# A change to a kernel

A Trainium2 kernel in Tile for eight cores. Each change is traced through the code before it is run; then its result is given, and at the end why.

## The inputs

From the reference program:

~~~python
D_MODEL = 1024
BATCH = 1
SEQ = 1024
DEPTH = 1
N_HEADS = 8
HEAD_DIM = 64
N_KV_HEADS = 2
GROUP = N_HEADS // N_KV_HEADS
ATTN_WIDTH = N_HEADS * HEAD_DIM
KV_WIDTH = 2 * N_KV_HEADS * HEAD_DIM
N_NSA_BRANCHES = 3
CMP_BLOCK = 32
CMP_STRIDE = 16
CMP_HIDDEN = 64
SEL_BLOCK = 64
SEL_TOP_N = 16
WINDOW = 512
Q_BLOCK = 128
POOL_GROUPS = 4
POOL_GROUP_DIM = 128
POOL_WIDTH = POOL_GROUPS * POOL_GROUP_DIM
POOL_WINDOWS = (2, 4, 8, 16)
N_MIXERS = 2
D_FF = 4 * D_MODEL
IN_WIDTH = ATTN_WIDTH + N_NSA_BRANCHES * KV_WIDTH + N_NSA_BRANCHES * N_HEADS + POOL_WIDTH + N_MIXERS * D_MODEL
EPS = 1e-6
NEG = -1e30
FORCE = 1e6
kernel_name = "nsa_pool_gated_hybrid"
_drawn_inputs = setup_float32
def setup_float32(seed: int = 0) -> dict:
    key = jax.random.key(0)
    ks = jax.random.split(key, 16)
    def nrm(k, shape, fan_in):
        return jax.random.normal(k, shape, jnp.float32) * (fan_in ** -0.5)
    def gain(k, shape):
        return 1.0 + 0.02 * jax.random.normal(k, shape, jnp.float32)
    return {
        "x": jax.random.normal(ks[0], (BATCH, SEQ, D_MODEL), jnp.float32),
        "norm1_g": gain(ks[1], (DEPTH, D_MODEL)),
        "w_in": nrm(ks[2], (DEPTH, D_MODEL, IN_WIDTH), D_MODEL),
        "cmp_pe": 0.02 * jax.random.normal(ks[3], (DEPTH, 2, CMP_BLOCK, HEAD_DIM), jnp.float32),
        "cmp_w1": nrm(ks[4], (DEPTH, 2, CMP_BLOCK, HEAD_DIM, CMP_HIDDEN), CMP_BLOCK * HEAD_DIM),
        "cmp_w2": nrm(ks[5], (DEPTH, 2, CMP_HIDDEN, HEAD_DIM), CMP_HIDDEN),
        "w_attn_proj": nrm(ks[6], (DEPTH, ATTN_WIDTH, D_MODEL), ATTN_WIDTH),
        "w_pool": nrm(ks[7], (DEPTH, POOL_GROUPS, POOL_GROUP_DIM, POOL_GROUP_DIM), POOL_GROUP_DIM),
        "pool_scale": gain(ks[8], (DEPTH, POOL_WIDTH)),
        "w_pool_proj": nrm(ks[9], (DEPTH, POOL_WIDTH, D_MODEL), POOL_WIDTH),
        "w_out": nrm(ks[10], (DEPTH, D_MODEL, D_MODEL), D_MODEL),
        "norm2_g": gain(ks[11], (DEPTH, D_MODEL)),
        "w_ff1": nrm(ks[12], (DEPTH, D_MODEL, D_FF), D_MODEL),
        "w_ff2": nrm(ks[13], (DEPTH, D_FF, D_MODEL), D_FF),
        "final_g": gain(ks[14], (D_MODEL,)),
    }
def setup_float32(seed=0):
    import zlib
    import numpy as np
    out = dict(_drawn_inputs(seed))
    spreads = {}
    factors = {'norm1_g': 4.742,
     'cmp_pe': 200.0,
     'pool_scale': 18.338,
     'norm2_g': 13.312,
     'final_g': 23.653}
    for name, (base, spread) in spreads.items():
        noise = np.random.default_rng([zlib.crc32(name.encode()), seed]).standard_normal(out[name].shape)
        drawn = base * np.exp(spread * noise) if base else spread * noise
        out[name] = __import__('jax').numpy.asarray(drawn.astype(out[name].dtype))
    for name, factor in factors.items():
        out[name] = (out[name] * factor).astype(out[name].dtype)
    return out
def setup_inputs():
    return {k: jnp.asarray(v).astype(jnp.bfloat16) for k, v in setup_float32(0).items()}
~~~

## The kernel

This version passes the check below. Parts that the changes do not touch are left out, as marked.

~~~python
from concourse import mybir
import concourse.bass as bass
from concourse.kernels.custom_comms.operand import DstId, remote_transfer
from concourse.libnrt import (
    TRN2_NUM_CORES_PER_NODE as NODE,
    PhysicalAddress,
    get_dma_mask_from_physical,
    logical_to_physical_core_id,
)
BF = mybir.dt.bfloat16
F32 = mybir.dt.float32
ALU = mybir.AluOpType
ACT = mybir.ActivationFunctionType
AX = mybir.AxisListType
ALL = [list(range(8))]
NEGM = -1e30
def input_shard_spec():
    every = ("core_a", "core_b", "hbm")
    return {"x": (None, every, None), "cmp_w1": (None, None, every, None, None)}
def kernel(tc, ins, outs):
    nc = tc.nc
    x_d = ins["x"][0]
# ... lines 23 to 25 left out
    with ExitStack() as es:
# ... lines 27 to 34 left out
        def big():
            return pb.tile([128, 1024], F32, name="big")
        def mm1(dt=F32):
            if dt == BF:
                return pm.tile([128, 1024], BF, name="mm1")
            return pm.tile([128, 512], F32, name="mm1")
        def one(pool, name, dt=F32):
            return pool.tile([128, 1024 if dt == BF else 512], dt, name=name)
        chain = []
        gate = []
        def sync_dep(inst, on, why):
            tc.add_manual_dep(inst.ins, on.ins.name,
                              mybir.DependencyInfo(mybir.DependencyClass.Sync, mybir.DependencyReason.DATA),
                              reason=why)
        def load(out, in_, depth=4):
            i = nc.sync.dma_start(out=out, in_=in_)
            if len(chain) >= depth:
                sync_dep(i, chain[-depth], "load pacing")
            if gate:
                sync_dep(i, gate.pop(), "exchange first")
            chain.append(i)
            return i
# ... lines 57 to 60 left out
        zeros = sb.tile([128, 512], BF, name="zeros")
        nc.vector.memset(zeros[:], 0.0)
        warm = sb.tile([128, 1], F32, name="warm")
        nc.scalar.activation(warm[:], zeros[:, 0:1], ACT.Tanh)
        x_sb = sb.tile([128, 1024], BF, name="x_sb")
        nc.sync.dma_start(out=x_sb[:], in_=x_d)
        gv = sb.tile([20, 128], BF, name="gv")
        nc.sync.dma_start(out=gv[0:8, :], in_=ins["norm1_g"][0].rearrange("(a b) -> a b", b=128))
        wa = e1.tile([128, 8, 1408], BF, name="wa")
        for c0, c1 in ((768, 1152), (0, 256), (256, 512), (512, 768), (1152, 1408)):
# ... lines 71 to 73 left out
        grow = sb.tile([1, 1024], BF, name="grow")
        nc.sync.dma_start(out=grow[:], in_=ins["final_g"][:].unsqueeze(0))
        pe_sb = sb.tile([32, 2, 64], BF, name="pe_sb")
        nc.sync.dma_start(out=pe_sb[:], in_=ins["cmp_pe"][0].rearrange("b l d -> l b d"))
        wpi = sb.tile([128, 8, 408], BF, name="wpi")
        w1s = sb.tile([128, 4, 64], BF, name="w1s")
# ... lines 80 to 83 left out
        w1g = sb.tile([128, 8, 256], BF, name="w1g")
        w1 = w1g[:].rearrange("p r (l h) -> p (r l) h", h=64)
        w2 = sb.tile([128, 64], BF, name="w2")
        def keep_warm(n):
            t = one(pf, "fill")
            for _ in range(n):
                nc.tensor.matmul(t[:, 0:512], lhsT=zeros[:, 0:128], rhs=zeros[:], start=True, stop=True)
        keep_warm(4)
        ident = sb.tile([128, 128], BF, name="ident")
        ones = sb.tile([128, 128], BF, name="ones")
        mhalf = sb.tile([128, 1], F32, name="mhalf")
        ii = e1.tile([128, 8, 2], F32, name="ii")
        aug = e1.tile([128, 3, 8, 64], BF, name="aug")
        QKt = sb.tile([128, 8, 400], BF, name="QKt")
        QK = QKt[:, :, 0:384].rearrange("p r (a b) -> p r a b", a=3)
        KC = sb.tile([128, 64], BF, name="KC")
        Tsend = e1.tile([64, 8, 400], BF, name="Tsend")
        Ts = Tsend[:, :, 0:384].rearrange("p r (a b) -> p r a b", a=3)
        Csend = e1.tile([128, 8, 128], BF, name="Csend")
        Nsend = e1.tile([128, 8, 134], BF, name="Nsend")
        C = sb.tile([128, 8, 128], BF, name="C")
        N = sb.tile([128, 8, 134], BF, name="N")
# ... lines 106 to 126 left out
        WIN = (2, 4, 8, 16)
        rec = sb.tile([128, 16], F32, name="rec")
        for c in range(16):
            nc.gpsimd.memset(rec[:, c:c + 1], 1.0 / (c + 1))
        bhs = sb.tile([128, 4, 16], BF, name="bhs")
# ... lines 132 to 137 left out
        def aug_T(k):
            t = one(po, "ops", BF) if k == 2 else mm1(BF)
            tv = t[:].rearrange("p (a b) -> p a b", a=8)
            for j in range(8):
                nc.tensor.transpose(tv[64:128, j, :], aug[:, k, j, :], ident[:])
            augT.append(tv)
        aug_T(0)
        aug_T(1)
        gT = sb.tile([128, 20], F32, name="gT")
        sq = e1.tile([128, 1024], BF, name="sq_junk")
        ss = e1.tile([128, 2], F32, name="ss_n1")
# ... lines 149 to 151 left out
        rs1 = e1.tile([128, 1], F32, name="rs_n1")
# ... lines 153 to 156 left out
        xs = e1.tile([128, 1024], BF, name="xs_n1")
        nc.vector.tensor_scalar(xs[:], x_sb[:], rs1[:], None, op0=ALU.mult)
        hT = sb.tile([128, 8, 128], BF, name="hT_n1")
        tg = one(po, "ops", BF)
        nc.tensor.transpose(tg[:, 0:8], gv[0:8, :], ident[0:8, 0:8])
        ta = pb.tile([128, 2048], BF, name="big")[:, 0:640].rearrange("p (a b) -> p a b", a=5)
        tb = one(pf, "fill", BF)[:, 0:384].rearrange("p (a b) -> p a b", a=3)
        for k in range(8):
            nc.tensor.transpose(ta[:, k, :] if k < 5 else tb[:, k - 5, :], xs[:, k * 128:(k + 1) * 128], ident[:])
        aug_T(2)
        nc.vector.tensor_copy(gT[:, 0:8], tg[:, 0:8])
        nc.vector.tensor_tensor(hT[:, 0:5, :], ta, gT[:, 0:5].unsqueeze(2).to_broadcast([128, 5, 128]), op=ALU.mult)
        for k in range(5, 8):
            nc.scalar.activation(hT[:, k, :], tb[:, k - 5, :], ACT.Copy, scale=gT[:, k:k + 1])
        nc.vector.tensor_copy(QK[64:128, :, 2, :], augT[2][64:128])
        nc.gpsimd.memset(Nsend[:], 1.0)
        tri = sb.tile([128, 128], BF, name="tri")
        nc.gpsimd.affine_select(out=tri[:], in_=zeros[:, 0:128], pattern=[[-1, 128]], compare_op=ALU.is_ge,
                                fill=NEGM, base=0, channel_multiplier=1)
        edg = sb.tile([128, 128], BF, name="edg")
        nc.gpsimd.affine_select(out=edg[:], in_=zeros[:, 0:128], pattern=[[1, 128]], compare_op=ALU.is_gt,
                                fill=NEGM, base=0, channel_multiplier=-1)
        dsel = sb.tile([128, 8], BF, name="dsel")
# ... lines 180 to 188 left out
        QC = sb.tile([128, 1024], BF, name="QC")
# ... lines 190 to 193 left out
        VC = sb.tile([128, 65], BF, name="VC")
        nc.gpsimd.memset(VC[:, 64:65], 1.0)
        mx = [sb.tile([128, 2, 8], F32, name=f"mx{i}") for i in range(4)]
        for i in range(4):
            nc.gpsimd.memset(mx[i][:], 0.0)
        def proj_T(t, n, cols):
            for k in range(8):
                nc.tensor.matmul(t[:, n * 128:(n + 1) * 128], lhsT=cols(k), rhs=hT[:, k, :],
                                 start=(k == 0), stop=(k == 7))
            return t[:, n * 128:(n + 1) * 128]
        def put(g, out, in_):
            return (nc.scalar.copy if g else nc.vector.tensor_copy)(out, in_)
        def cols(c):
            return lambda k: wa[:, k, c:c + 128]
        gth = e1.tile([128, 24], F32, name="gth")
        def proj_V(br):
            t = one(po, "ops") if br else one(pf, "fill")
            c, n = ((896, 128), (1152, 152))[br]
            for k in range(8):
                nc.tensor.matmul(t[:, 0:n], lhsT=hT[:, k, :], rhs=wa[:, k, c:c + n], start=(k == 0), stop=(k == 7))
            if br:
                nc.scalar.activation(gth[:], t[:, 128:152], ACT.Tanh, scale=0.5)
            for g in range(2):
                put(br and not g, Nsend[:, 4 * g:4 * g + 4, br * 65:br * 65 + 64],
                    t[:, g * 64:(g + 1) * 64].unsqueeze(1).to_broadcast([128, 4, 64]))
        Kc = e1.tile([64, 2, 2, 128], BF, name="Kc")
# ... lines 220 to 226 left out
        for a in range(2):
# ... lines 228 to 232 left out
            for z in range(2):
                dst = Ts[:, 4 * a + z:4 * a + 4:2, 0, :]
                if z:
                    lastT = nc.scalar.activation(dst, tv[z * 64:z * 64 + 64], ACT.Copy, scale=0.125)
                else:
                    nc.vector.tensor_scalar(dst, tv[z * 64:z * 64 + 64], 0.125, None, op0=ALU.mult)
        proj_V(0)
        Cc = e1.tile([128, 2, 128], BF, name="Cc")
# ... lines 241 to 247 left out
        u = sb.tile([128, 512], BF, name="u")
# ... lines 249 to 252 left out
        fg = sb.tile([128, 1024], BF, name="fg")
        def gains():
            for q in range(2):
                t = one(po, "ops") if q else one(pf, "fill")
                nc.tensor.matmul(t[:], lhsT=ones[0:1, :], rhs=grow[:, q * 512:(q + 1) * 512], start=True, stop=True)
                nc.scalar.copy(fg[:, q * 512:(q + 1) * 512], t[:])
                yield
        t = mm1(BF)
        nc.tensor.transpose(t[:, 0:20], gv[:], ident[0:20, 0:20])
        nc.scalar.copy(gT[:, 8:20], t[:, 8:20])
        peT = sb.tile([128, 32], BF, name="peT")
        t = mm1(BF)
        nc.tensor.transpose(t[:, 0:32], pe_sb[:].rearrange("l b d -> l (b d)"), ident[0:32, 0:32])
        nc.scalar.copy(peT[:], t[:, 0:32])
        keep_warm(4)
        lastN = nc.vector.tensor_scalar(Nsend[:, :, 130:133], gth[:].rearrange("p (h b) -> p h b", b=3), 0.5, 0.5,
                                        op0=ALU.mult, op1=ALU.add)
        with tc.collective(replica_groups=ALL, shared_outs=[QKt[0:64], C[:], N[:], w1g[:]], sems=4) as cc:
            pat = "R p S f -> S p R f"
            cc.remote_dma_broadcast_einops(QKt[0:64], Tsend[:], remote_sem=cc.sems[2], rearrange=pat)
            cc.remote_dma_broadcast_einops(C[:], Csend[:], remote_sem=cc.sems[0], rearrange=pat)
            cc.remote_dma_broadcast_einops(N[:], Nsend[:], remote_sem=cc.sems[1], rearrange=pat)
            cc.remote_dma_broadcast_einops(w1g[:], w1s[:].rearrange("p a b -> p (a b)"), remote_sem=cc.sems[3],
                                           repeat="R p f -> S p R f")
            cc.wait_inc(cc.sems[2], 16, acquire=[QKt[0:64]])
            cc.wait_inc(cc.sems[0], 16, acquire=[C[:]])
            cc.wait_inc(cc.sems[1], 16, acquire=[N[:]])
            cc.wait_inc(cc.sems[3], 16, acquire=[w1g[:]])
        gate.append(lastC)
        pid = nc.sync.partition_id()
        load(wpi[:, 2:5, :], w_in_d[:, 2:5, 1408:1816], depth=9)
        load(wpi[:, 5:8, :], w_in_d[:, 5:8, 1408:1816], depth=9)
        gate.append(lastN)
        load(w2[:], ins["cmp_w2"][0].rearrange("b h e -> (b h) e"), depth=9)
        uall = sb.tile([128, 8, 64], BF, name="uall")
        us = sb.tile([128, 8, 64], BF, name="us")
        uh = sb.tile([128, 64], BF, name="uh")
        def u_proj():
# ... lines 291 to 301 left out
            nc.scalar.copy(uh[:], t[:, 0:64])
            with tc.collective(replica_groups=ALL, shared_outs=[uall[:]], sems=1) as cc:
                cc.remote_dma_broadcast_einops(uall[:], uh[:], remote_sem=cc.sems[0], repeat="R p f -> S p R f")
                cc.wait_inc(cc.sems[0], 16, acquire=[uall[:]])
        bms = sb.tile([128, 4, 128], BF, name="bms")
        for g, w in enumerate(WIN):
            nc.gpsimd.memset(bms[:, g, :], 1.0 / w)
            nc.gpsimd.affine_select(out=bms[:, g, :], in_=bms[:, g, :], pattern=[[-1, 128]],
# ... lines 310 to 312 left out
        two = sb.tile([128, 128], BF, name="two")
        nc.gpsimd.tensor_scalar(two[:], ident[:], 2.0, None, op0=ALU.mult)
        rat = sb.tile([128, 4, 16], F32, name="rat")
        nc.gpsimd.memset(rat[:], 0.0)
        self_ = sb.tile([128, 9], F32, name="self_")
        def select():
            for b in range(2):
                nc.gpsimd.tensor_copy(self_[b * 64:b * 64 + 64, :], QKt[0:64, 0, 385:394])
            for g, w in enumerate(WIN):
                nc.gpsimd.tensor_scalar(rat[:, g, 0:w], rec[:, 0:w], float(w), -1.0, op0=ALU.mult, op1=ALU.add)
            nc.gpsimd.tensor_scalar(rat[:], rat[:], self_[:, 8:9], 1.0, op0=ALU.mult, op1=ALU.add)
            nc.gpsimd.tensor_tensor(bms[:, :, 0:16], bms[:, :, 0:16], rat[:], op=ALU.mult)
            nc.gpsimd.tensor_tensor(bms[:], bms[:], ident[:].unsqueeze(1).to_broadcast([128, 4, 128]),
                                    op=ALU.subtract)
        def halo_sel():
            nc.gpsimd.tensor_tensor(us[:], uall[:], self_[:, 0:8].unsqueeze(2).to_broadcast([128, 8, 64]), op=ALU.mult)
        wpl = sb.tile([128, 4, 128], BF, name="wpl")
        wpp = sb.tile([128, 4, 1024], BF, name="wpp")
        wap = sb.tile([128, 4, 1024], BF, name="wap")
        wsel = sb.tile([128, 8, 256], BF, name="wsel")
# ... lines 333 to 337 left out
        Cp = [sb.tile([128, 1024], BF, name=f"Cp{z}") for z in range(2)]
        for z in range(2):
            nc.gpsimd.tensor_tensor(Cp[z][:].rearrange("p (c l) -> p c l", l=16),
                                    C[:].rearrange("p r t -> p (r t)").rearrange("p (c l) -> p c l", l=16),
                                    peT[:, z * 16:z * 16 + 16].unsqueeze(1).to_broadcast([128, 64, 16]), op=ALU.add)
        hall = wp.tile([128, 8, 1024], BF, name="wbig")
        with tc.collective(replica_groups=ALL, shared_outs=[hall[:]], sems=1) as cc:
            cc.remote_dma_broadcast_einops(hall[:], hT[:].rearrange("p a b -> p (a b)"), remote_sem=cc.sems[0],
                                           repeat="R p f -> S p R f")
            cc.wait_inc(cc.sems[0], 16, acquire=[hall[:]])
        for q in range(4):
            load(wap[:, q:q + 1, :], ins["w_attn_proj"][0].rearrange("(g c) d -> c g d", c=128)[:, q:q + 1, :])
        def load_big(src_fn, name="wbig"):
            w = wp.tile([128, 8, 1024], BF, name=name)
            for q in range(8):
                load(w[:, q:q + 1, :], src_fn(q))
            return w
# ... lines 355 to 358 left out
        wf2 = [wp.tile([128, 8, 1024], BF, name="wbig") for _ in range(4)]
        PC = ((0, 512), (512, 768), (768, 1024))
        for c0, c1 in PC:
            n = 1024 // (c1 - c0)
            for m in range(4):
                for q in range(8 // n):
                    load(wf2[m][:, q * n:(q + 1) * n, c0:c1], f2v[:, m * 8 + q * n:m * 8 + (q + 1) * n, c0:c1])
        e1s.close()
        e2s = es.enter_context(ExitStack())
        e2 = e2s.enter_context(tc.sbuf_pool(name="e2", bufs=1, reuse_waits="tile"))
        hg = e2.tile([128, 64], BF, name="hg")
        nc.vector.memset(hg[:, 63:64], 0.0)
        def compress():
# ... lines 372 to 377 left out
            hx = e2.tile([128, 64], F32, name="hx")
            nc.scalar.copy(hx[:, 0:63], t[:, 0:63])
            yield
            h2_ = e2.tile([128, 64], F32, name="h2_")
            nc.vector.tensor_tensor(h2_[:, 0:63], hx[:, 0:63], hx[:, 0:63], op=ALU.mult)
            nc.vector.tensor_scalar(h2_[:, 0:63], h2_[:, 0:63], 0.044715, 1.0, op0=ALU.mult, op1=ALU.add)
            nc.vector.tensor_tensor(h2_[:, 0:63], h2_[:, 0:63], hx[:, 0:63], op=ALU.mult)
            yield
            nc.scalar.activation(h2_[:, 0:63], h2_[:, 0:63], ACT.Tanh, scale=0.7978845608028654)
            yield
            nc.vector.scalar_tensor_tensor(hg[:, 0:63], h2_[:, 0:63], 1.0, hx[:, 0:63], op0=ALU.add, op1=ALU.mult)
            yield
            t = mm1()
            nc.tensor.matmul(t[0:64, 0:64], lhsT=w2[0:64, :], rhs=hg[0:64, :], start=True, stop=True)
            t2 = mm1()
            for z in range(2):
                nc.tensor.matmul(t2[z * 64:z * 64 + 64, 64:128], lhsT=hg[64:128, :], rhs=w2[64:128, :], start=True,
                                 stop=True)
            nc.scalar.activation(KC[0:64, :], t[0:64, 0:64], ACT.Copy, scale=0.5)
            nc.scalar.activation(VC[:, 0:64], t2[:, 64:128], ACT.Copy, scale=0.5)
            yield
        slope = sb.tile([128, 1], F32, name="slope")
        nc.vector.tensor_copy(slope[64:68, :], QKt[0:4, 0, 384:385])
        nc.vector.tensor_scalar(QK[64:68, :, 0, :], QK[64:68, :, 0, :], slope[64:68, :], None, op0=ALU.mult)
        KR = 128
        def q_cmp():
            nc.vector.tensor_copy(QC[0:64, :].rearrange("p (a b) -> p a b", a=8), QK[0:64, :, 0, :])
            nc.vector.tensor_scalar(KC[64:65, :], KC[64:65, :], slope[64:65, :], None, op0=ALU.mult)
        o_all = sb.tile([128, 8, 64], BF, name="o_all")
        ocw = e2.tile([128, 8, 64], F32, name="ocw")
        def cmp_attn():
            S = big()
# ... lines 410 to 413 left out
            mc = e2.tile([128, 8], F32, name="mc")
            nc.vector.tensor_reduce(mc[:], Sv, axis=AX.X, op=ALU.max)
            nc.vector.tensor_scalar(mc[:], mc[:], -1e20, None, op0=ALU.max)
            sc = e2.tile([128, 8, 64], F32, name="sc")
            nc.vector.tensor_tensor(sc[:], Sv, mc[:].unsqueeze(2).to_broadcast([128, 8, 64]), op=ALU.subtract)
            yield
            Pc = e2.tile([128, 512], BF, name="Pc")
# ... lines 421 to 423 left out
            for a in range(4):
                nc.tensor.transpose(t[:, a * 128:(a + 1) * 128], Pc[:, a * 128:(a + 1) * 128], ident[:])
            PcT = e2.tile([128, 4, 128], BF, name="PcT")
            nc.scalar.copy(PcT[:].rearrange("p a b -> p (a b)"), t[:, 0:512])
            yield
            ob = [big()[:, 0:512].rearrange("p (a b) -> p a b", a=4) for _ in range(2)]
            for i in range(8):
                z = i % 2
                nc.tensor.matmul(ob[z][:, i // 2, 0:65], lhsT=PcT[z * 64:z * 64 + 64, i // 2, :],
                                 rhs=VC[z * 64:z * 64 + 64, :], start=True, stop=True)
            rc = e2.tile([128, 8], F32, name="rc")
            for z in range(2):
                nc.vector.tensor_scalar(rc[:, z::2], ob[z][:, :, 64], 1e-30, None, op0=ALU.max)
            nc.vector.reciprocal(rc[:], rc[:])
            nc.vector.tensor_tensor(rc[:], rc[:], N[:, :, 130], op=ALU.mult)
            for z in range(2):
                nc.vector.tensor_tensor(ocw[:, z::2, :], ob[z][:, :, 0:64],
                                        rc[:, z::2].unsqueeze(2).to_broadcast([128, 4, 64]), op=ALU.mult)
        def max_pass(hf):
            for jj in range(2):
                i = hf * 2 + jj
                if i < 4:
                    S = big()
                    n = i + 1
                    for br in range(2):
                        o = br * 512
                        nc.tensor.matmul(S[:, o:o + n * 128], lhsT=QK[0:KR, i, 0, :], rhs=QK[0:KR, 0:n, 1 + br, :],
                                         start=True, stop=False)
                        nc.tensor.matmul(S[:, o + i * 128:o + n * 128], lhsT=ident[:], rhs=tri[:], start=False, stop=True)
                    nc.vector.tensor_reduce(mx[hf][:, :, i], S[:].rearrange("p (b f) -> p b f", b=2)[:, :, 0:n * 128],
                                            axis=AX.X, op=ALU.max)
                    if jj:
                        nm = sb.tile([128, 16], BF, name=f"nm{hf}")
# ... lines 457 to 460 left out
                for br in range(2):
                    k0 = 0 if br == 0 else max(0, i - 4)
                    S = big()
                    n = i + 1 - k0
                    for c0 in range(0, n, 4):
                        cn = min(4, n - c0)
                        last = c0 + cn == n
                        edge = br == 1 and c0 == 0 and i >= 4
                        nc.tensor.matmul(S[:, c0 * 128:(c0 + cn) * 128], lhsT=QK[0:KR, i, 0, :],
                                         rhs=QK[0:KR, k0 + c0:k0 + c0 + cn, 1 + br, :], start=True,
                                         stop=not (last or edge))
                        if last:
                            nc.tensor.matmul(S[:, (n - 1) * 128:n * 128], lhsT=ident[:], rhs=tri[:], start=False,
                                             stop=not edge)
                        if edge:
                            nc.tensor.matmul(S[:, 0:128], lhsT=ident[:], rhs=edg[:], start=False, stop=True)
                    nc.vector.tensor_reduce(mx[hf][:, br, i:i + 1], S[:, 0:n * 128], axis=AX.X, op=ALU.max)
                    if jj and br:
                        nm = sb.tile([128, 16], BF, name=f"nm{hf}")
# ... lines 480 to 482 left out
            t = mm1(BF)
            nc.tensor.transpose(t[96:112, 0:128], nm[:], ident[:], tile_position=(0, 96))
            nc.vector.tensor_tensor(
                QK[96:112, hf * 2:hf * 2 + 2, 0, :],
# ... lines 487 to 489 left out
        wsum = []
        last_pv = [None]
        def exp_pass(hf):
            q_lo = hf * 2
            got = []
            for br in range(2):
                segs = []
                for kt in range(0, q_lo + 2):
                    a = max(kt, q_lo)
                    b = q_lo + 1 if br == 0 else min(q_lo + 1, kt + 4)
                    if a <= b:
                        segs.append((kt, a, b + 1))
                banks = []
                for s in sorted(segs, key=lambda s: s[1] - s[2]):
                    for bk in banks:
                        if sum(z[2] - z[1] for z in bk) + s[2] - s[1] <= 4:
                            bk.append(s)
                            break
                    else:
                        banks.append([s])
                P = e2.tile([128, len(banks) * 512], BF, name=f"P{hf}{br}")
                where = {}
                for b0, bk in enumerate(banks):
                    S = mm1()
                    off = 0
                    for kt, a, b in bk:
                        n = (b - a) * 128
                        diag = a == kt
                        edge = br == 1 and b - 1 == kt + 4
                        nc.tensor.matmul(S[:, off:off + n], lhsT=QK[0:KR, kt, 1 + br, :],
                                         rhs=QK[0:KR, a:b, 0, :], start=True, stop=not (diag or edge))
                        if diag:
                            nc.tensor.matmul(S[:, off:off + 128], lhsT=tri[:], rhs=ident[:], start=False,
                                             stop=not edge)
                        if edge:
                            nc.tensor.matmul(S[:, off + n - 128:off + n], lhsT=edg[:], rhs=ident[:], start=False,
                                             stop=True)
                        for i in range(a, b):
# ... lines 528 to 531 left out
                    yield
                got.append(where)
            ops = one(po, "ops")
            ov = ops[:, 0:260].rearrange("p (a b c) -> p a b c", a=2, b=2)
            for z in range(2):
                i = q_lo + z
                for br in range(2):
                    kts = sorted(kt for (kt, ii_) in got[br] if ii_ == i)
                    for n_, kt in enumerate(kts):
                        pv = nc.tensor.matmul(ov[:, z, br, :], lhsT=got[br][(kt, i)],
                                              rhs=N[:, kt, br * 65:br * 65 + 65], start=(n_ == 0),
                                              stop=(n_ == len(kts) - 1))
            rl = e2.tile([128, 2, 2], F32, name=f"rl{hf}")
            nc.vector.reciprocal(rl[:], ov[:, :, :, 64])
            nc.vector.tensor_tensor(rl[:], rl[:], N[:, q_lo:q_lo + 2, 131:133], op=ALU.mult)
            wt = e2.tile([128, 2, 2, 64], F32, name=f"wt{hf}")
            nc.vector.tensor_tensor(wt[:], ov[:, :, :, 0:64], rl[:].unsqueeze(3).to_broadcast([128, 2, 2, 64]),
                                    op=ALU.mult)
            nc.vector.tensor_tensor(wt[:, :, 0, :], wt[:, :, 0, :], wt[:, :, 1, :], op=ALU.add)
            wsum.append((q_lo, wt))
            last_pv[0] = pv
        def flush(eng=nc.vector):
            while wsum:
                q_lo, wt = wsum.pop(0)
                eng.tensor_tensor(o_all[:, q_lo:q_lo + 2, :], wt[:, :, 0, :], ocw[:, q_lo:q_lo + 2, :],
                                        op=ALU.add)
        th = [sb.tile([128, 8, 128], BF, name=f"th{z}") for z in range(2)]
        gsend = [sb.tile([128, 8, 128], BF, name=f"gsend{z}") for z in range(2)]
        def th_of(m, q):
            return th[q][:, m * 4:m * 4 + 4, :]
        def merge_gates():
            for ct in range(2):
                for z in range(2):
                    t = big() if ct else one(pf, "fill")
                    for k in range(8):
                        nc.tensor.matmul(t[:, 0:512], lhsT=wsel[:, k, ct * 128:(ct + 1) * 128],
                                         rhs=hall[:, z * 4:z * 4 + 4, k * 128:(k + 1) * 128], start=(k == 0), stop=(k == 7))
                        if k == 7:
                            nc.scalar.activation(gsend[ct][:, z * 4:z * 4 + 4, :],
                                                 t[:, 0:512].rearrange("p (a b) -> p a b", a=4), ACT.Tanh, scale=0.5)
                        if k % 2:
                            yield
        om = sb.tile([128, 8, 64], BF, name="om")
        swap = ExitStack()
        gates_cc = []
        om = sb.tile([128, 8, 64], BF, name="om")
        swap = ExitStack()
        swap_cc = []
        def open_swap():
            swap_cc.append(swap.enter_context(tc.collective(replica_groups=ALL, shared_outs=[th[0][:], th[1][:], om[:]], sems=3)))
        def send_even():
            swap_cc[0].remote_dma_broadcast_einops(th[0][:], gsend[0][:], remote_sem=swap_cc[0].sems[0],
                                                   rearrange="R p S f -> S p R f")
        bb = sb.tile([128, 8, 128], BF, name="bb")
        def pool_branch():
# ... lines 587 to 591 left out
            for R in range(8):
                nc.tensor.matmul(halo[:, 0:64], lhsT=ident[:], rhs=us[:, R, :], start=(R == 0), stop=(R == 7))
            hs = sb.tile([128, 4, 16], F32, name="hs")
            nc.scalar.copy(hs[:].rearrange("p a b -> p (a b)"), halo[:, 0:64])
            pT = sb.tile([128, 4, 128], BF, name="pT")
            tv = t[:, 0:512].rearrange("p (a b) -> p a b", a=4)
            nc.scalar.copy(pT[:, :, 16:128], tv[:, :, 16:128])
            nc.vector.tensor_tensor(pT[:, :, 0:16], tv[:, :, 0:16], hs[:], op=ALU.add)
            yield
            yield
# ... lines 602 to 604 left out
            yp = sb.tile([128, 4, 128], BF, name="yp")
# ... lines 606 to 609 left out
            for q in range(2):
# ... lines 611 to 617 left out
                nc.vector.scalar_tensor_tensor(bb[:, q * 4:q * 4 + 4, :], th_of(1, q), 1.0,
                                               t[:, 0:512].rearrange("p (a b) -> p a b", a=4), op0=ALU.add, op1=ALU.mult)
                yield
        def run(*streams):
            streams = [iter(x) for x in streams]
            while streams:
                for x in list(streams):
                    if next(x, run) is run:
                        streams.remove(x)
        def weave(*streams):
            nxt = sorted((lo + (i + 0.5) / n * (hi - lo) + 1e-4 * k, k)
                         for k, (x, n, lo, hi) in enumerate([(*s_, 1)[:4] for s_ in streams]) for i in range(n))
            for _, k in nxt:
                next(streams[k][0], None)
        def some(x, n):
            for _ in range(n):
                if next(x, run) is run:
                    return
                yield
        def late(n, x):
            for _ in range(n):
                yield
            yield from x
# ... lines 641 to 648 left out
        def play(score):
            for x in score.split():
                if x in calls:
                    calls[x]()
                else:
                    next(streams[x], None)
        play("m0 m0 g m1 m0 m1 g u m2 e0 u u m1 e0 m2 u e0 e1 u m2 e1 c m2 e1 c u S H B m3 c e1 m2 c m3 e1 Q e2 m3 e2 f c"
             " m3 e2 f f m3 e2 a f e2 a e2 f f a e2 f a f G F e3 f p e3 f e3 f p e3 f e3 p e3 e3 p e3")
        flush()
        cc = swap_cc[0]
        pat = "R p S f -> S p R f"
        cc.remote_dma_broadcast_einops(om[:], o_all[:], remote_sem=cc.sems[1], rearrange=pat)
        run(fill)
        cc.remote_dma_broadcast_einops(th[1][:], gsend[1][:], remote_sem=cc.sems[2], rearrange=pat)
        cc.wait_inc(cc.sems[0], 16, acquire=[th[0][:]])
        cc.wait_inc(cc.sems[1], 16, acquire=[om[:]])
        cc.wait_inc(cc.sems[2], 16, acquire=[th[1][:]])
        swap.close()
        e2s.close()
        lt = es.enter_context(tc.sbuf_pool(name="lt", bufs=1, reuse_waits="tile"))
        play("p p")
        oT = lt.tile([128, 4, 128], BF, name="oT")
# ... lines 671 to 673 left out
        for g in range(4):
            nc.tensor.transpose(tv[:, g, :], omf[:, g * 128:(g + 1) * 128], ident[:])
        nc.vector.tensor_copy(oT[:, 0:2, :], tv[:, 0:2, :])
        nc.scalar.copy(oT[:, 2:4, :], tv[:, 2:4, :])
        yT = lt.tile([128, 8, 128], BF, name="yT")
        for q in range(2):
# ... lines 680 to 687 left out
            ya = lt.tile([128, 4, 128], BF, name=f"ya{q}")
            nc.vector.scalar_tensor_tensor(ya[:], th_of(0, q), 1.0, tv, op0=ALU.add, op1=ALU.mult)
            nc.vector.tensor_tensor(yT[:, q * 4:q * 4 + 4, :], ya[:], bb[:, q * 4:q * 4 + 4, :], op=ALU.add)
        pc = ((0, 512), (512, 768), (768, 1024))
        xp = [one(po, "ops"), one(pf, "fill"), big()]
        for p, (c0, c1) in zip(xp, pc):
            nc.tensor.matmul(p[:, 0:c1 - c0], lhsT=two[:], rhs=x_sb[:, c0:c1], start=True, stop=False)
        def project(n, kh):
            c0, c1 = pc[n]
            for k in range(kh * 4, kh * 4 + 4):
                nc.tensor.matmul(xp[n][:, 0:c1 - c0], lhsT=yT[:, k, :], rhs=wo[:, 2 * (k % 4) + k // 4, c0:c1],
                                 start=False, stop=(k == 7))
        for n in range(3):
            project(n, 0)
        x2 = lt.tile([128, 1024], F32, name="x2")
        x2b = lt.tile([128, 1024], BF, name="x2b")
        h2T = lt.tile([128, 8, 128], BF, name="h2T")
        ht = [mm1(BF)[:, 0:512].rearrange("p (a b) -> p a b", a=4),
              mm1(BF)[:, 0:256].rearrange("p (a b) -> p a b", a=2),
              pb.tile([128, 2048], BF, name="big")[:, 0:256].rearrange("p (a b) -> p a b", a=2)]
        def turn(n):
            c0, c1 = pc[n]
            for k in range(c0 // 128, c1 // 128):
                nc.tensor.transpose(ht[n][:, k - c0 // 128, :], x2b[:, k * 128:(k + 1) * 128], ident[:])
        def half(eng, n, a, b):
            src = xp[n][:, a - pc[n][0]:b - pc[n][0]]
            if eng is nc.scalar:
                nc.scalar.activation(x2b[:, a:b], src, ACT.Copy, scale=0.5)
            else:
                nc.vector.tensor_scalar(x2b[:, a:b], src, 0.5, None, op0=ALU.mult)
        def gain(eng, n, ks):
            k0 = pc[n][0] // 128
            if eng is nc.scalar:
                for k in ks:
                    nc.scalar.activation(h2T[:, k, :], ht[n][:, k - k0, :], ACT.Copy, scale=gT[:, 8 + k:9 + k])
            else:
                a, b = ks[0], ks[-1] + 1
                nc.vector.tensor_tensor(h2T[:, a:b, :], ht[n][:, a - k0:b - k0, :],
                                        gT[:, 8 + a:8 + b].unsqueeze(2).to_broadcast([128, b - a, 128]), op=ALU.mult)
        project(0, 1)
        half(nc.vector, 0, 0, 256)
        half(nc.scalar, 0, 256, 512)
        project(1, 1)
        half(nc.scalar, 1, 512, 768)
        turn(0)
        project(2, 1)
        gain(nc.vector, 0, (0, 1))
        gain(nc.scalar, 0, (2, 3))
        turn(1)
        half(nc.vector, 2, 768, 1024)
        gain(nc.scalar, 1, (4, 5))
        turn(2)
        gain(nc.vector, 2, (6,))
        gain(nc.scalar, 2, (7,))
        for p, (c0, c1) in zip(xp, pc):
            nc.scalar.activation(x2[:, c0:c1], p[:, 0:c1 - c0], ACT.Copy, scale=0.5)
        def sumsq(src, n, out, eng):
            sq = lt.tile([128, 512], BF, name="sqj")
            if eng is nc.scalar:
                nc.scalar.activation(sq[:, 0:n], src, ACT.Square, scale=1.0 / 32, accum_out=out)
            else:
                nc.vector.scalar_tensor_tensor(sq[:, 0:n], src, 1.0 / 1024, src, op0=ALU.mult, op1=ALU.mult,
                                               accum_out=out)
        ss2 = lt.tile([128, 2], F32, name="ss2")
        r2 = lt.tile([128, 1], F32, name="r2")
        for q in range(2):
            sumsq(x2[:, q * 512:(q + 1) * 512], 512, ss2[:, q:q + 1], nc.vector)
        nc.vector.tensor_scalar(r2[:], ss2[:, 0:1], ss2[:, 1:2], 1e-6, op0=ALU.add, op1=ALU.add)
        nc.vector.reciprocal(r2[:], r2[:])
        fT = lt.tile([128, 32, 128], BF, name="fT")
        for j4 in range(8):
            t = mm1()
            for jj in range(4):
                j = j4 * 4 + jj
                w = wf1[j // 8]
                c = (j % 8) * 128
                for k in range(8):
                    nc.tensor.matmul(t[:, jj * 128:(jj + 1) * 128], lhsT=w[:, k, c:c + 128], rhs=h2T[:, k, :],
                                     start=(k == 0), stop=(k == 7))
            fr = lt.tile([128, 512], BF, name=f"fr{j4 % 2}")
            nc.scalar.activation(fr[:], t[:], ACT.Relu)
            if j4 == 7:
                nc.scalar.activation(warm[:], r2[:], ACT.Sqrt)
            nc.vector.tensor_tensor(fT[:, j4 * 4:j4 * 4 + 4, :].rearrange("p a b -> p (a b)"), fr[:], fr[:], op=ALU.mult)
        x3 = lt.tile([128, 1024], F32, name="x3")
        ss3 = lt.tile([128, 4], F32, name="ss3")
        xg = [lt.tile([128, c1 - c0], BF, name=f"xg{c0}") for c0, c1 in PC]
        ssum = lt.tile([128, 1], F32, name="ssum")
        for n, (c0, c1) in enumerate(PC):
            acc = big()
            for j in range(32):
                nc.tensor.matmul(acc[:, 0:c1 - c0], lhsT=fT[:, j, :], rhs=wf2[j // 8][:, j % 8, c0:c1], start=(j == 0),
                                 stop=(j == 31))
            nc.vector.scalar_tensor_tensor(x3[:, c0:c1], acc[:, 0:c1 - c0], r2[:], x2[:, c0:c1], op0=ALU.mult,
                                           op1=ALU.add)
            if n < 2:
                sumsq(x3[:, c0:c1], c1 - c0, ss3[:, n:n + 1], nc.scalar)
            else:
                sumsq(x3[:, c0:c1], c1 - c0, ss3[:, 2:3], nc.scalar)
                nc.scalar.activation(ssum[:], ss3[:, 2:3], ACT.Sqrt, bias=ss3[:, 3:4])
            nc.vector.tensor_tensor(xg[n][:, 0:c1 - c0], x3[:, c0:c1], fg[:, c0:c1], op=ALU.mult)
            if n == 1:
                nc.vector.tensor_scalar(ss3[:, 3:4], ss3[:, 0:1], ss3[:, 1:2], 1e-6, op0=ALU.add, op1=ALU.add)
        nc.vector.reciprocal(ssum[:], ssum[:])
        order.close()
        ev = lt.tile([128, 8, 1024], BF, name="ev")
        evs = lt.tile([128, 8], F32, name="evs")
        nc.gpsimd.memset(ev[:], 0.0)
        nc.gpsimd.memset(evs[:], 1.0)
        nodes = [[logical_to_physical_core_id(lg, par, trn_type="TRN2") for lg in range(NODE)] for par in range(2)]
        with tc.collective(replica_groups=ALL, shared_outs=[ev[:], evs[:]], sems=3) as cc:
            for arm in tc.SwitchCoreId([mybir.EngineType.Pool], n=NODE if nodes[0] == nodes[1] else 4 * NODE):
                phys = nodes[arm.node_id_4 & 1]
                lg = phys.index(arm.pa.phys)
                r = lg % 8
                masks = [get_dma_mask_from_physical(phys[lg - r + q], phys[lg - r]) for q in range(8)]
                if r:
                    pa = PhysicalAddress.from_phys(phys[lg - r])
                    def to0(h, src, dst):
                        return remote_transfer(dst_ids=[DstId(rid=pa.rid, pnc=pa.pnc)], dma_engine_mask=masks[r],
                                               remote_sem=cc.sems[h].sem, src=src, dst=dst)
                    for h, (c0, c1) in enumerate(PC):
                        cc.remote_dma_fused([to0(h, xg[h][:], ev[:, r, c0:c1])])
                    cc.remote_dma_fused([to0(2, ssum[:], evs[:, r:r + 1])])
                else:
                    n = sum(bin(m).count("1") for m in masks[1:])
                    cc.wait_entry_barrier(synchronizes=[ev[:], evs[:]])
                    for h, (c0, c1) in enumerate(PC):
                        cc.wait_inc(cc.sems[h], n * (2 if h == 2 else 1),
                                    acquire=[ev[:, 1:8, c0:c1]] + ([evs[:, 1:8]] if h == 2 else []))
        outr = out_d.rearrange("(r p) f -> p r f", r=8)
        ob = wp.tile([128, 8, 1024], BF, name="wbig")
        for h, (c0, c1) in enumerate(PC):
            nc.vector.tensor_scalar(ob[:, 0, c0:c1], xg[h][:], ssum[:], None, op0=ALU.mult)
        nc.sync.dma_start(out=outr[:, 0, :], in_=ob[:, 0, :])
        for r in (2, 4, 6, 1, 3, 5, 7):
            nc.vector.tensor_scalar(ob[:, r, :], ev[:, r, 0:1024], evs[:, r:r + 1], None, op0=ALU.mult)
            nc.sync.dma_start(out=outr[:, r, :], in_=ob[:, r, :])
~~~

## The check

Each version is built for the chip and then run in the instruction-level simulator with its race detector on. The run must end, and the outputs must be finite and agree with the reference within bounds. A version can fail by a data race, a semaphore race, a deadlock, NaN or inf, wrong values, a read of memory that it has not written, or a refusal by the build. The simulator fills memory that was never written with NaN and refuses most reads of bytes that still belong to an earlier tile. Tile gives a tile its slot at its first write; tiles of one tag take their slots in the order in which the code first writes them, while other ready work may be reordered; a deadlock over slots is found when the kernel is built. The race detector takes semaphore waits and drains, with what follows from them, as order. Queue order serves between TensorE's matmuls and transposes, except in the row-tile case below; on another engine it does not order a compute instruction's write after an earlier compute instruction's read, whatever the distance. It also counts as data races, when nothing orders them, two engines on one PSUM bank and 32-partition quadrant, reads included; two matmuls from different row tiles of one tiling mode into one bank and quadrant; and two Pool instructions in which different Q7 cores both read or both write the same 16 partitions, the cores being counted from each operand's start partition. A wait on an engine's compute instruction covers its earlier compute instructions. Most reads of SBUF or PSUM bytes last written under another tensor's name are refused, padding included.

## Change 1, to the kernel above

~~~diff
--- before.py
+++ after.py
@@ -752,8 +752,14 @@
         r2 = lt.tile([128, 1], F32, name="r2")
         for q in range(2):
             sumsq(x2[:, q * 512:(q + 1) * 512], 512, ss2[:, q:q + 1], nc.vector)
-        nc.vector.tensor_scalar(r2[:], ss2[:, 0:1], ss2[:, 1:2], 1e-6, op0=ALU.add, op1=ALU.add)
-        nc.vector.reciprocal(r2[:], r2[:])
+        m2 = lt.tile([128, 1], F32, name="m2")
+        nc.vector.tensor_scalar(m2[:], ss2[:, 0:1], ss2[:, 1:2], 1e-6, op0=ALU.add, op1=ALU.add)
+        nc.vector.reciprocal(r2[:], m2[:])
+        xr = lt.tile([128, 2, 256], BF, name="xr")
+        nc.vector.tensor_scalar(xr[:, 0, :], x2[:, 768:1024], m2[:], None, op0=ALU.mult)
+        nc.vector.scalar_tensor_tensor(xr[:, 1, :], x2[:, 768:1024], m2[:], xr[:, 0, :], op0=ALU.mult, op1=ALU.subtract)
+        r2s = lt.tile([128, 1], F32, name="r2s")
+        nc.vector.tensor_scalar(r2s[:], r2[:], 1.0 / 32, None, op0=ALU.mult)
         fT = lt.tile([128, 32, 128], BF, name="fT")
         for j4 in range(8):
             t = mm1()
@@ -769,33 +775,41 @@
             if j4 == 7:
                 nc.scalar.activation(warm[:], r2[:], ACT.Sqrt)
             nc.vector.tensor_tensor(fT[:, j4 * 4:j4 * 4 + 4, :].rearrange("p a b -> p (a b)"), fr[:], fr[:], op=ALU.mult)
-        x3 = lt.tile([128, 1024], F32, name="x3")
+        x3 = lt.tile([128, 768], F32, name="x3")
         ss3 = lt.tile([128, 4], F32, name="ss3")
-        xg = [lt.tile([128, c1 - c0], BF, name=f"xg{c0}") for c0, c1 in PC]
+        xg = [lt.tile([128, c1 - c0], BF, name=f"xg{c0}")[:] for c0, c1 in PC[:2]]
+        xl = lt.tile([128, 129], F32, name="xl")
+        xg.append(xl[:, 0:128].bitcast(BF))
+        rs = xl[:, 128:129]
         ssum = lt.tile([128, 1], F32, name="ssum")
         for n, (c0, c1) in enumerate(PC):
             acc = big()
+            if n == 2:
+                for z in range(2):
+                    nc.tensor.matmul(acc[:, 0:256], lhsT=ident[:], rhs=xr[:, z, :], start=(z == 0), stop=False)
             for j in range(32):
-                nc.tensor.matmul(acc[:, 0:c1 - c0], lhsT=fT[:, j, :], rhs=wf2[j // 8][:, j % 8, c0:c1], start=(j == 0),
-                                 stop=(j == 31))
-            nc.vector.scalar_tensor_tensor(x3[:, c0:c1], acc[:, 0:c1 - c0], r2[:], x2[:, c0:c1], op0=ALU.mult,
-                                           op1=ALU.add)
+                nc.tensor.matmul(acc[:, 0:c1 - c0], lhsT=fT[:, j, :], rhs=wf2[j // 8][:, j % 8, c0:c1],
+                                 start=(j == 0 and n < 2), stop=(j == 31))
             if n < 2:
+                nc.vector.scalar_tensor_tensor(x3[:, c0:c1], acc[:, 0:c1 - c0], r2[:], x2[:, c0:c1], op0=ALU.mult,
+                                               op1=ALU.add)
                 sumsq(x3[:, c0:c1], c1 - c0, ss3[:, n:n + 1], nc.scalar)
+                nc.vector.tensor_tensor(xg[n], x3[:, c0:c1], fg[:, c0:c1], op=ALU.mult)
             else:
-                sumsq(x3[:, c0:c1], c1 - c0, ss3[:, 2:3], nc.scalar)
+                sq = lt.tile([128, 512], BF, name="sqj")
+                nc.scalar.activation(sq[:, 0:256], acc[:, 0:256], ACT.Square, scale=r2s[:], accum_out=ss3[:, 2:3])
                 nc.scalar.activation(ssum[:], ss3[:, 2:3], ACT.Sqrt, bias=ss3[:, 3:4])
-            nc.vector.tensor_tensor(xg[n][:, 0:c1 - c0], x3[:, c0:c1], fg[:, c0:c1], op=ALU.mult)
+                nc.vector.scalar_tensor_tensor(xg[n], acc[:, 0:256], r2[:], fg[:, c0:c1], op0=ALU.mult,
+                                               op1=ALU.mult)
             if n == 1:
                 nc.vector.tensor_scalar(ss3[:, 3:4], ss3[:, 0:1], ss3[:, 1:2], 1e-6, op0=ALU.add, op1=ALU.add)
-        nc.vector.reciprocal(ssum[:], ssum[:])
+        nc.vector.reciprocal(rs, ssum[:])
         order.close()
-        ev = lt.tile([128, 8, 1024], BF, name="ev")
-        evs = lt.tile([128, 8], F32, name="evs")
+        ev = lt.tile([128, 8, 513], F32, name="ev")
         nc.gpsimd.memset(ev[:], 0.0)
-        nc.gpsimd.memset(evs[:], 1.0)
+        EC = ((0, 256), (256, 384), (384, 513))
         nodes = [[logical_to_physical_core_id(lg, par, trn_type="TRN2") for lg in range(NODE)] for par in range(2)]
-        with tc.collective(replica_groups=ALL, shared_outs=[ev[:], evs[:]], sems=3) as cc:
+        with tc.collective(replica_groups=ALL, shared_outs=[ev[:]], sems=3) as cc:
             for arm in tc.SwitchCoreId([mybir.EngineType.Pool], n=NODE if nodes[0] == nodes[1] else 4 * NODE):
                 phys = nodes[arm.node_id_4 & 1]
                 lg = phys.index(arm.pa.phys)
@@ -806,20 +820,22 @@
                     def to0(h, src, dst):
                         return remote_transfer(dst_ids=[DstId(rid=pa.rid, pnc=pa.pnc)], dma_engine_mask=masks[r],
                                                remote_sem=cc.sems[h].sem, src=src, dst=dst)
-                    for h, (c0, c1) in enumerate(PC):
-                        cc.remote_dma_fused([to0(h, xg[h][:], ev[:, r, c0:c1])])
-                    cc.remote_dma_fused([to0(2, ssum[:], evs[:, r:r + 1])])
+                    for h, (c0, c1) in enumerate(EC):
+                        dst = ev[:, r, c0:c1]
+                        cc.remote_dma_fused([to0(h, xl[:], dst) if h == 2 else to0(h, xg[h], dst.bitcast(BF))])
                 else:
                     n = sum(bin(m).count("1") for m in masks[1:])
-                    cc.wait_entry_barrier(synchronizes=[ev[:], evs[:]])
-                    for h, (c0, c1) in enumerate(PC):
-                        cc.wait_inc(cc.sems[h], n * (2 if h == 2 else 1),
-                                    acquire=[ev[:, 1:8, c0:c1]] + ([evs[:, 1:8]] if h == 2 else []))
+                    cc.wait_entry_barrier(synchronizes=[ev[:]])
+                    for h, (c0, c1) in enumerate(EC):
+                        cc.wait_inc(cc.sems[h], n, acquire=[ev[:, 1:8, c0:c1]])
         outr = out_d.rearrange("(r p) f -> p r f", r=8)
         ob = wp.tile([128, 8, 1024], BF, name="wbig")
+        def scaled(r, src, c0, c1, by):
+            nc.vector.tensor_scalar(ob[:, r, c0:c1], src, by, None, op0=ALU.mult)
         for h, (c0, c1) in enumerate(PC):
-            nc.vector.tensor_scalar(ob[:, 0, c0:c1], xg[h][:], ssum[:], None, op0=ALU.mult)
+            scaled(0, xg[h], c0, c1, rs)
         nc.sync.dma_start(out=outr[:, 0, :], in_=ob[:, 0, :])
         for r in (2, 4, 6, 1, 3, 5, 7):
-            nc.vector.tensor_scalar(ob[:, r, :], ev[:, r, 0:1024], evs[:, r:r + 1], None, op0=ALU.mult)
-            nc.sync.dma_start(out=outr[:, r, :], in_=ob[:, r, :])
+            for c0, c1 in ((0, 512), (512, 1024)) if r == 2 else ((0, 1024),):
+                scaled(r, ev[:, r, c0 // 2:c1 // 2].bitcast(BF), c0, c1, ev[:, r, 512:513])
+                nc.sync.dma_start(out=outr[:, r, c0:c1], in_=ob[:, r, c0:c1])
~~~

### Trace

1. The diff, hunk by hunk.
 - Norm-2 tail: the sum goes to a new tile `m2`, `r2` becomes its reciprocal, and new tiles `xr` [128,2,256] BF and `r2s` [128,1] F32 appear.
 - `x3` shrinks to 768 columns. `xg[0]` and `xg[1]` become APs. `xl` [128,129] F32 holds `xg[2]` as a BF view of columns 0:128 and `rs` in column 128.
 - Final loop: in trip n=2, two identity matmuls seed `acc`, the `x3` step is dropped, and ScalarE and VectorE read `acc` directly. `reciprocal` now writes `rs`.
 - `ev` becomes [128,8,513] F32 and `evs` goes. `EC` gives F32 column ranges.
 - Exchange: one transfer per semaphore, and the wait counts are all `n`.
 - Output: `scaled` reads BF views of `ev`; row 2 is split in two.

2. Algebra of the seed. Is the residual still added with weight one? Before, x3 = acc·r2 + x2 with r2 = 1/m2. Now acc starts as m2·x2, so acc·r2 = x2 + r2·ff. `xr[:, 0, :]` is bf16(x2·m2). `xr[:, 1, :]` is (x2·m2) minus that, from `op0=ALU.mult, op1=ALU.subtract` with in1 = `xr[:, 0, :]`. The sum of the two planes loses only the rounding of the residual plane, roughly 2^-17 relative, well below the bf16 rounding of `xg`. VectorE computes in fp32, and `m2` is an F32 pointer scalar. The weights match.

3. Sum of squares. `Square` with `scale=r2s[:]` gives (acc·r2/32)² = x3²/1024, the same as the old `scale=1.0 / 32` on x3. The scale may be a [128,1] pointer operand. `accum_out` adds fp32 results into `ss3[:, 2:3]`. `Sqrt` then adds `ss3[:, 3:4]`, which is written at the end of trip n=1 from `ss3[:, 0:1]` and `ss3[:, 1:2]` plus 1e-6. `xg[2]` = acc·r2·fg, as before. These values agree.

4. PSUM accumulation by hand. `acc = big()` is 1024 F32, and columns 0:256 sit in its first bank.
 - n=0: j=0 has `start=(j == 0 and n < 2)` True, j=16 False, j=31 stops.
 - n=2: z=0 starts, z=1 has start False and adds, then j=0 has start False and adds, j=31 stops.
 The group is single: no other start falls in that bank between, because the tile belongs to this trip alone. All matmuls use K=128 and M=128, so no other row tile enters. `ident`, `xr`, `fT` and `wf2` are all bf16 SBUF operands. The accumulation is sound.

5. Do ScalarE's `Square` and VectorE's product collide on this bank? Both read `acc[:, 0:256]`, and the Trainium skill says that reads against reads on one bank and quadrant collide too. Tile serializes any two engines' accesses to one bank within a tensor, so the second of the two waits for the first. The VectorE instruction has one PSUM input; `fg` is in SBUF and `r2` is a pointer scalar. Its output goes to SBUF, so the narrow-write rule for PSUM does not apply. Closed by Tile's bank dependency.

6. Sources and writers. `x2[:, 768:1024]` is written by the loop over `zip(xp, pc)` at p=2, before `sumsq` reads it. Both planes of `xr` are written before the matmuls. `r2` keeps its reader `warm`. `x3` is now touched only at 0:512 and 512:768, within 768. The tile `sq` in trip 2 has the same tag, shape and dtype as in `sumsq`, so the slot reuse is the old one: the tile from trip 1 has no later reader. Python's `m2` does not disturb `play`, whose "m2" is a string.

7. Space. Per partition, `x3` gives back 1024 bytes and `xr` takes 1024. `ev` takes 8·513·4 = 16416, against 16384 + 32 before. `xl` takes 516 (544 padded) against 512; `m2` and `r2s` add 32 each padded. The growth is about 96 bytes; the full total cannot be formed with lines left out.

8. Views. `xl[:, 0:128].bitcast(BF)` is 256 BF, the width of PC[2]. `rs` is at byte 512, 4-aligned. Are all bytes that the transfer sends written? Columns 0:128 come from the VectorE product and column 128 from `nc.vector.reciprocal(rs, ssum[:])`, so all 516 bytes are written, under the one tensor `xl`. Tile's dependencies make the send wait for both. Read as F32, each word's exponent comes from the finite upper bf16, so no NaN arises from packing, and the DMA makes no cast since both sides are F32.

9. Transfers. h=0: `xg[0]` 512 BF to `ev[:, r, 0:256]` as 512 BF. h=1: 256 BF to 256:384 as 256 BF. h=2: `xl` 129 F32 to 384:513. Shapes and dtypes match. Row stride is 2052 bytes, a multiple of 4; r=7 ends at 8·513, the tile's end. The ranges are disjoint.

10. Semaphores. Could the old factor 2 still be needed? Formerly h=2 had two transfers, `xg[2]` and `ssum`; now there is one. Each sender r raises each semaphore by the popcount of its mask, so seven senders give `n` on every one. Waiting for `n` is the complete count, and no increment is left over. Every semaphore keeps its own wait.

11. The memset against arriving data. `nc.gpsimd.memset(ev[:], 0.0)` precedes the collective with `shared_outs=[ev[:]]`, and core 0 keeps `wait_entry_barrier(synchronizes=[ev[:]])`. The former ones in `evs` are gone: on cores 1 to 7 the scalar `ev[:, r, 512:513]` is 0 and the product is 0·0 = 0, finite and the same zeros as 0·1.

12. Output. Row 2 first trip: `ev[:, 2, 0:256]` as BF gives 512 columns, times `ev[:, 2, 512:513]`; second trip 256:512. Rows 1 and 3 to 7 use 0:512, giving 1024. The data columns 0:512 exclude the scale in column 512. On core 0 the acquires cover 0:256, 256:384 and 384:513 of rows 1 to 7, so each VectorE read is ordered after arrival. Row 0 uses `xg[h]` and `rs`, its own data. `ob` pieces are each written before their store.

13. Weighing. No fault follows from the printed lines. The riskiest new access is the receipt of `xl` into columns 384:513, with data and scale in one transfer; `cc.wait_inc(cc.sems[h], n, acquire=[ev[:, 1:8, c0:c1]])` closes it. The remaining doubt is the build: about 96 bytes of growth, and byte views inside the remote transfer. The forecast is a pass.

Verdict before the run: it passes the check (chance of passing: 83 in 100).

### Result

The version passed the check.

## Why change 1 passed

A near version produced NaN or inf:

~~~text
concourse.bass_interp.WorkerFailure: Worker process crashed during simulation: 8 (exit code 1)
Worker 8 raised bass_rust.NonfiniteError: xg768_1586 has 1 nan elements, 0.0030281007751937986%
~~~

From that version to this one (the hunks that bear on the fault; 2 others are left out):

~~~diff
--- before.py
+++ after.py
@@ -778,6 +778,8 @@
         x3 = lt.tile([128, 768], F32, name="x3")
         ss3 = lt.tile([128, 4], F32, name="ss3")
-        xg = [lt.tile([128, c1 - c0 + 2 * (c1 == 1024)], BF, name=f"xg{c0}") for c0, c1 in PC]
-        rs = xg[2][:, 256:258].bitcast(F32)
+        xg = [lt.tile([128, c1 - c0], BF, name=f"xg{c0}")[:] for c0, c1 in PC[:2]]
+        xl = lt.tile([128, 129], F32, name="xl")
+        xg.append(xl[:, 0:128].bitcast(BF))
+        rs = xl[:, 128:129]
         ssum = lt.tile([128, 1], F32, name="ssum")
         for n, (c0, c1) in enumerate(PC):
@@ -804,7 +806,7 @@
         nc.vector.reciprocal(rs, ssum[:])
         order.close()
-        ev = lt.tile([128, 8, 1026], BF, name="ev")
+        ev = lt.tile([128, 8, 513], F32, name="ev")
         nc.gpsimd.memset(ev[:], 0.0)
-        EC = PC[:2] + ((768, 1026),)
+        EC = ((0, 256), (256, 384), (384, 513))
         nodes = [[logical_to_physical_core_id(lg, par, trn_type="TRN2") for lg in range(NODE)] for par in range(2)]
         with tc.collective(replica_groups=ALL, shared_outs=[ev[:]], sems=3) as cc:
@@ -820,5 +822,6 @@
                                                remote_sem=cc.sems[h].sem, src=src, dst=dst)
                     for h, (c0, c1) in enumerate(EC):
-                        cc.remote_dma_fused([to0(h, xg[h][:], ev[:, r, c0:c1])])
+                        dst = ev[:, r, c0:c1]
+                        cc.remote_dma_fused([to0(h, xl[:], dst) if h == 2 else to0(h, xg[h], dst.bitcast(BF))])
                 else:
                     n = sum(bin(m).count("1") for m in masks[1:])
~~~

The change packs the last column block and the row scale into one tile so that one transfer carries both. The fragile place is the dtype of the view through which that tile is read.

In the near version `xg768` was BF, 258 wide, with `rs = xg[2][:, 256:258].bitcast(F32)`. An F32 reciprocal fills two BF columns, and its low 16 bits are arbitrary mantissa bits. Read as bf16, they can have an all-ones exponent and a nonzero mantissa, which is a NaN. The message fits: 128·258 = 33024 elements, and 1/33024 is 0.003028%, so one partition held such a low half. The exact instruction that tripped it is not named. The percentage shows that all 33024 elements of the tile were counted as bf16, its declared dtype. The send of `xg[h][:]` also read the whole tile as bf16, so the message does not tell a check by the declared dtype from one by the access's dtype.

`xl = lt.tile([128, 129], F32, name="xl")` turns this round. `rs` is a true F32 in column 128. In columns 0:128 each word's exponent lies in the upper bf16, a finite product, so the word is finite. The BF view `xl[:, 0:128].bitcast(BF)` leaves the scale out.

`ev = lt.tile([128, 8, 513], F32, name="ev")` keeps the same on the receiving side, and `to0(h, xl[:], dst)` sends F32 to F32. That a BF `ev` would also have been flagged was not run.

On a chip. No chip run of this version is shown, and a pass in the simulator leaves that open.

The trace in hindsight. The forecast was right. Step 8 decided it: each F32 word takes its exponent from the finite upper bf16, and all 516 bytes of `xl` are written. Step 9 carries the same dtype through the transfer.

Recounted and holding: the growth of 96 bytes in step 7, `ev` at 16416 bytes, the row stride of 2052 bytes, and the wait of `n` for one transfer per semaphore.

Step 13 placed the main risk on the receipt and `wait_inc`, while the near run shows that the dtype of the view the send reads through was the sharper one; step 8 had closed it.

The result settles step 13's doubts on space and on byte views in the remote transfer. It also settles, for the simulator, the bank order that step 5 left to Tile.

To carry over. When a change packs an F32 scalar beside bf16 data in one tile, check the bits under the dtype of each view through which they are read: the low half of an F32 can be a bf16 NaN, while two finite bf16 values always form a finite F32.
